# A change to a kernel

A Trainium2 kernel in Tile. Each change is traced through the code before it is run; then its result is given, and at the end why.

## The inputs

From the reference program:

~~~python
D_MODEL = 1024
BATCH = 1
SEQ = 256
DEPTH = 2
N_HEADS = 8
N_KV_HEADS = 2
HEAD_DIM = 64
Q_PER_KV = N_HEADS // N_KV_HEADS
ATTN_WIDTH = N_HEADS * HEAD_DIM
KV_WIDTH = N_KV_HEADS * HEAD_DIM
N_BRANCH = 3
CMP_LEN = 32
CMP_STRIDE = 16
CMP_HIDDEN = 128
SEL_LEN = 64
SEL_TOPK = 16
N_LOCAL_SEL = 2
WINDOW = 512
Q_BLOCK = 64
CONV_WIDTH = D_MODEL // 2
CONV_KERNEL = 31
MIX_WIDTH = ATTN_WIDTH + CONV_WIDTH
IN_WIDTH = ATTN_WIDTH + 6 * KV_WIDTH + N_HEADS * N_BRANCH + 2 * CONV_WIDTH
ROPE_THETA = 500000.0
ROPE_DIM = HEAD_DIM // 4
D_FF = 7 * D_MODEL // 2
N_EXPERTS = 8
TOP_K = 2
MOE_BLOCK = 128
EPS = 1e-6
GRID_W = 64
CTX_LEN = 256
N_MIXERS = 4
ROPE_THETA_2 = 10000.0
NEG_INF = -1e30
Q_BLOCK_2 = 128
D_FF_2 = -(-(8 * D_MODEL) // (3 * 256)) * 256
SWA_HEADS = D_MODEL // HEAD_DIM
SWA_KV_HEADS = 4
SWA_WINDOW = 128
NA_HEADS = D_MODEL // HEAD_DIM
NA_KH = 8
NA_KW = 16
NA_QCB = 16
NA_SLAB = 2 * NA_KW
POOL_WINDOWS = (2, 4, 8, 16)
POOL_GROUPS = len(POOL_WINDOWS)
def setup_inputs(seed=0):
    out = dict(first_inputs(seed))
    for name, value in second_inputs(seed + 1).items():
        if name != "x":
            out[name + "_2"] = value
    return out
def setup_inputs(seed=0):
    import zlib
    import numpy as np
    out = dict(_drawn_inputs(seed))
    spreads = {}
    factors = {'q_norm_g': 5.591,
     'k_norm_g': 4.055,
     'cmp_pos_k': 7.355,
     'conv_ln_b': 3.106,
     'b_ada_2': 6.117,
     'g_mix_2': 8.0,
     'g_ffn_2': 3.683,
     'swa_g_q_2': 8.0,
     'swa_g_k_2': 8.0,
     'swa_sink_2': 8.0,
     'na_g_q_2': 8.0,
     'na_g_k_2': 8.0,
     'na_rpb_2': 8.0}
    for name, (base, spread) in spreads.items():
        noise = np.random.default_rng([zlib.crc32(name.encode()), seed]).standard_normal(out[name].shape)
        drawn = base * np.exp(spread * noise) if base else spread * noise
        out[name] = jnp.asarray(drawn.astype(out[name].dtype))
    for name, factor in factors.items():
        out[name] = (out[name] * factor).astype(out[name].dtype)
    return out
~~~

## The kernel

This version passes the check below. Parts that the changes do not touch are left out, as marked.

~~~python
from contextlib import ExitStack
import math
import numpy as np
import concourse.bass as bass
import concourse.tile as tile
from concourse import mybir
F32 = mybir.dt.float32
F32R = mybir.dt.float32r
BF16 = mybir.dt.bfloat16
I32 = mybir.dt.int32
AF = mybir.ActivationFunctionType
OP = mybir.AluOpType
# ... lines 13 to 15 left out
S = 256
HD = 64
# ... lines 18 to 72 left out
class Net:
# ... lines 74 to 88 left out
    def acc(self, name="acc"):
        return self.ps.tile([128, 512], F32, tag="acc", bufs=4, name=name)
    def mm(self, name="mm", dt=F32):
        return self.ps.tile([128, 512], dt, tag="mm", bufs=4, name=name)
# ... lines 93 to 97 left out
        raw = (pool or self.wp).tile([128, 4, 512], F32, tag="raw", bufs=bufs or self.nraw, name="raw")
# ... lines 99 to 117 left out
        raw = self.wp.tile([128, 4, 512], F32, tag="raw", bufs=self.nraw, name=name + "_raw")
# ... lines 119 to 128 left out
        mm = self.nc.tensor.matmul
        mm(out, lh, rh, start=start, stop=False, **kw)
        mm(out, ll, rh, start=False, stop=False, **kw)
        mm(out, lh, rl, start=False, stop=stop, **kw)
# ... lines 133 to 332 left out
    def brow(self, pool, src, n, tag, bufs=1, eng=None):
# ... lines 334 to 352 left out
    def mixer1(self, l):
# ... lines 354 to 356 left out
        with ExitStack() as es:
# ... lines 358 to 399 left out
            kT = pool.tile([P, 2, 2, 2, S], F32R, name="kT")
            for t in range(2):
# ... lines 402 to 416 left out
                for br in range(2):
# ... lines 418 to 421 left out
                    nc.vector.tensor_copy(kT[:, :, :, br, t * P:(t + 1) * P],
                                          pt.bitcast(F32).rearrange("p (a b t) -> p a b t", a=2, b=2))
            yield 1
# ... lines 425 to 427 left out
            def pair(c):
                kv = c // 2
                def probs():
                    return [self.attn1_head(pool, 2 * c + j, kv, qT, kT, gt) for j in range(2)]
                def pv(heads):
                    po = self.mm("po")[:, :S]
                    q = slice(32 * c, 32 * c + 32)
                    for br in range(2):
                        pT = [self.attn1_T(pool, p[br], br) for p in heads]
                        self.pair(po, [v[:, 0, br, kv]] * 2, [z[:, 0:256] for z in pT], br == 0, False)
                        self.pair(po[:, P:], [v[:, 1, br, kv]] * 2, [z[:, 256:384] for z in pT], False, False)
                    for j in range(2):
                        o = slice(64 * j, 64 * j + 64)
                        nc.tensor.matmul(po[o], vb[q, o], pc[q, :], start=False, stop=True, tile_position=(32 * c, 64 * j))
                    self.split(mah[:, c, :], mal[:, c, :], po)
                return probs, pv
            steps(2)
            self.pipeline((pair(c) for c in range(4)), fill, self.msteps)
# ... lines 446 to 482 left out
        mm = self.nc.tensor.matmul
        mm(out, wh, xh, start=start, stop=False, **kw)
        mm(out, wh, xl, start=False, stop=False, **kw)
        mm(out, wl, xh, start=False, stop=stop, **kw)
    def pair(self, out, v, p, start, stop):
        for j in range(2):
            self.nc.tensor.matmul(out[64 * j:64 * j + 64], v[j], p[j], start=start, stop=stop, tile_position=(0, 64 * j))
# ... lines 490 to 503 left out
    def attn1_head(self, pool, h, kv, qT, kT, gt):
# ... lines 505 to 510 left out
        for t in range(2):
            w = P * (t + 1)
            sc = self.acc("sc").rearrange("p (b k) -> p b k", b=2)
            nc.tensor.matmul(sc[:, :, :w], qT[:, h, t * P:(t + 1) * P], kT[:, kv, 0, :, :w], start=True, stop=False)
# ... lines 515 to 517 left out
            nc.tensor.matmul(sc[:, :, :w], qT[:, h, t * P:(t + 1) * P], kT[:, kv, 1, :, :w], start=False, stop=True)
# ... lines 519 to 645 left out
    def conv(self, l, pool, xh, xl, parts):
# ... lines 647 to 653 left out
        for j in range(4):
# ... lines 655 to 664 left out
            yield
            if j:
                self.conv_taps(l, pool, hp, y, j - 1)
                yield
        self.conv_taps(l, pool, hp, y, 3)
        yield
# ... lines 671 to 713 left out
    def ffn1(self):
# ... lines 715 to 717 left out
        with tc.tile_pool(name="ffn1", bufs=1) as pool:
# ... lines 719 to 724 left out
            def down(s, hh, hl):
                for n in range(2):
                    w = self.slab(wd[s * 512:(s + 1) * 512, n * 512:(n + 1) * 512], 4, 512, "wd")
                    yield n
# ... lines 729 to 733 left out
            for s in range(ns):
# ... lines 735 to 738 left out
                yield 1
                su = self.slab(wu[:, c], 8, 512, "wu")
                yield 1
                self.ffn_in(xh, xl, sg, su, S, hh, hl, pool)
                yield 1
                if prev:
                    yield from down(*prev)
                prev = (s, hh, hl)
            yield from down(*prev)
# ... lines 748 to 803 left out
    def overflow(self, th, tl, pos, gate, cnt):
# ... lines 805 to 810 left out
        with tc.If(most > P):
            with tc.tile_pool(name="over", bufs=1) as pool:
                no = pool.tile([P, 1], F32, name="no")
                nc.vector.memset(no, -1.0)
                with tc.For_i(0, NE, 1) as e:
# ... lines 816 to 844 left out
                    def weights(src):
                        raw = self.load(src, pool, 1)
                        for i in range(0, 4, 2):
                            wh, wl = (pool.tile([P, 2, 512], F32R, name="ow" + y) for y in "hl")
                            self.split(wh, wl, raw[:, i:i + 2])
                            for k in range(2):
                                yield wh[:, k], wl[:, k]
# ... lines 852 to 904 left out
        nc.vector.tensor_tensor(m64(eq), m64(eq), bc(self.c["before"][:, None, :], [P, 2, 64]), op=OP.mult)
# ... lines 906 to 1040 left out
    def ada(self, pool, i, own=0):
# ... lines 1042 to 1068 left out
        for n, (s, h) in enumerate(halves):
            while len(raws) < min(n + ahead, len(halves)):
                load(*halves[len(raws)])
            yield
# ... lines 1073 to 1108 left out
    def last_tok(self, weights, f, tiles):
        for n in range(2):
            o = slice(n * 512, (n + 1) * 512)
            w = weights(o)
            for ts in (tiles,) if n == 0 else [(t,) for t in tiles]:
# ... lines 1114 to 1118 left out
                for b, t in zip(bk, ts):
                    yield o, t, b
    def proj256(self, w, xs, order, dst):
        for n in order:
            b = self.acc("pj")
            xh, xl = xs[n]
            for t in range(2):
                if t or n != order[0]:
                    yield
                o = slice(t * 128, (t + 1) * 128)
                for k in range(8):
                    self.mm3(b[:, 256 * t:256 * t + 256], xh[:, k, o], xl[:, k, o], w[k][0], w[k][1], k == 0, k == 7)
            self.nc.scalar.copy(dst[:, 2 * n:2 * n + 2].rearrange("p t h d -> p (t h d)"), b)
    def rope_axial(self, pool, v):
        nc = self.nc
        sh = [128, 2, 4, 2, 16]
        rp = self.c["rope2"].rearrange("p (t i a f) -> p t i a f", t=2, i=2, a=2)
        cb, sb = bc(rp[:, :, 0, None], sh), bc(rp[:, :, 1, None], sh)
        t1, t2 = (pool.tile(sh, F32, tag=f"rx{i}", bufs=1, name=f"rx{i}") for i in range(2))
        v6 = v.rearrange("p t h (a x f) -> p t h a x f", a=2, x=2)
        x1, x2 = v6[:, :, :, :, 0], v6[:, :, :, :, 1]
        nc.vector.tensor_tensor(t1, x1, sb, op=OP.mult)
        nc.vector.tensor_tensor(t2, x2, sb, op=OP.mult)
        nc.vector.tensor_tensor(x1, x1, cb, op=OP.mult)
        nc.vector.tensor_tensor(x2, x2, cb, op=OP.mult)
        nc.vector.tensor_tensor(x1, x1, t2, op=OP.subtract)
        nc.vector.tensor_tensor(x2, x2, t1, op=OP.add)
    @staticmethod
    def all(gen):
        for _ in gen:
            pass
    @staticmethod
    def pipeline(units, fill, steps, lead=0):
        last, n = None, 0
        for _ in range(lead):
            next(fill, None)
        u = next(units)
        while u:
            probs, pv = u
            p = probs()
            for _ in range(steps[n % len(steps)]):
                next(fill, None)
            u = next(units, None)
            if last:
                last[0](last[1])
            last = pv, p
            n += 1
        last[0](last[1])
    def heads_pv(self, pool, out, v, p, chunks, perm, first, last):
        P = 128
        for i in range(0, chunks, 2):
            z = []
            for j in range(2):
                pt = self.mm("pt")
                for k in range(2):
                    for t in range(2):
                        self.nc.tensor.transpose(pt[:, (2 * k + t) * P:(2 * k + t + 1) * P], p[j](t, i + k), perm)
                z.append(pool.tile([P, 512], F32, tag="pT", bufs=self.npT, name="pT"))
                self.copy_pT(z[-1], pt)
            for k in range(2):
                self.pair(out, [v(i + k, j) for j in range(2)], [y[:, 256 * k:256 * k + 256] for y in z], first and i + k == 0,
                          last and i + k == chunks - 1)
    def copy_pT(self, z, pt):
        self.nc.scalar.copy(z, pt)
    def swa(self, hc):
        nc, a, tc = self.nc, self.a, self.tc
        P = 128
        x = self.x
        with ExitStack() as es:
            pool = es.enter_context(tc.tile_pool(name="swa", bufs=1))
            xs = [[pool.tile([P, 8, 256], F32R, tag=z + "lc"[who], name=z) for z in ("xh", "xl")] for who in range(2)]
            for who, h in ((1, hc), (0, x)):
                self.norm_T(*xs[who], [(h, 0, self.mcol(0, who, 1), self.mcol(0, who, 0))])
            gq = self.brow(pool, a["swa_g_q_2"][0], HD, "gq")
            gk = self.brow(pool, a["swa_g_k_2"][0], HD, "gk")
            sink = self.brow(pool, a["swa_sink_2"][0], 16, "sink")
            nsink = pool.tile([P, 16], F32, name="nsink")
            nc.gpsimd.tensor_scalar(nsink, sink, -1.0, None, op0=OP.mult)
            wq = a["swa_w_qkv_2"][0]
            kk = pool.tile([P, 4, 4, HD], F32, name="kk")
            v = pool.tile([P, 4, 4, HD], F32, name="v")
            wk, w0 = (self.slab256(wq[:, o:o + 256], "wk") for o in (1024, 0))
            q0 = pool.tile([P, 4, 4, HD], F32, tag="qr", bufs=2, name="qr")
            self.all(self.proj256(wk, xs, (1,), kk))
            self.all(self.proj256(w0, xs, (1,), q0))
            self.all(self.proj256(wk, xs, (0,), kk))
            self.head_rms(pool, kk.rearrange("p t h d -> p (t h) d"), [(0, 16, gk)], eng="VV")
            self.rope_axial(pool, kk[:, 0:2])
            main, es2 = pool, ExitStack()
            pool = es2.enter_context(tc.tile_pool(name="swa_a", bufs=1))
            self.npT, self.np = 4, 12
            m = []
            q = {}
            def queries():
                for g in range(4):
                    if g == 0:
                        qr = q0
                        yield from self.proj256(w0, xs, (0,), qr)
                    else:
                        qr = main.tile([P, 4, 4, HD], F32, tag="qr", bufs=2, name="qr")
                        yield from self.proj256(self.slab256(wq[:, g * 256:(g + 1) * 256], "wq"), xs, (1, 0), qr)
                    self.head_rms(main, qr.rearrange("p t h d -> p (t h) d"), [(0, 16, gq)], eng="VP" if g else "VV")
                    self.rope_axial(main, qr[:, 0:2])
                    q[g] = keys(g), qr
                    if g == 0:
                        yield
                        yield from self.proj256(self.slab256(wq[:, 1280:1536], "wv"), xs, (1, 0), v)
            def units():
                for g in range(4):
                    while g not in q:
                        next(fill)
                    if g % 2 == 0:
                        m.append(main.tile([P, 4, 512], F32, tag="xhl" if g else "m", name="m"))
                    for c in range(2):
                        yield from pair(g, c, *q[g])
            def keys(g):
                kT = pool.tile([P, 2, 512], F32R, tag="kT", bufs=2, name="kT")
                kl = pool.tile([P, 4, 2, 2, HD], F32R, tag="kq", bufs=1, name="kl")
                self.split(kl[:, :, 0], kl[:, :, 1], bc(kk[:, :, g, None, :], [P, 4, 2, HD]))
                for i in range(2):
                    pt = self.mm("kt", F32R)
                    for t in range(4):
                        nc.tensor.transpose(pt[:, t * P:(t + 1) * P], kl[:, t, i].rearrange("p a d -> p (a d)"), self.identr)
                    nc.scalar.copy(kT[:, i], pt.bitcast(F32))
                return kT
            def pair(g, c, kT, qr):
                ql = pool.tile([P, 4, 2, 2, HD], F32R, tag="kq", bufs=1, name="ql")
                self.split(ql[:, :, :, 0], ql[:, :, :, 1], qr[:, :, 2 * c:2 * c + 2])
                qT = pool.tile([P, 2, 512], F32R, tag="qT", bufs=2, name="qT")
                for j in range(2):
                    pt = self.mm("qt", F32R)
                    for t in range(4):
                        nc.tensor.transpose(pt[:, t * P:(t + 1) * P], ql[:, t, j].rearrange("p a d -> p (a d)"), self.identr)
                    nc.scalar.copy(qT[:, j], pt.bitcast(F32))
                po = []
                for ctx in range(2):
                    def probs(ctx=ctx):
                        return [self.swa_probs(pool, 4 * g + 2 * c + j, ctx, qT[:, j], kT, sink, nsink) for j in range(2)]
                    def pv(p, ctx=ctx):
                        if not ctx:
                            po.append(self.mm("po"))
                        self.heads_pv(pool, po[0][:, 256 * ctx:256 * ctx + 256], lambda k, h: v[:, 2 * ctx + k, g],
                                      [lambda t, k, y=y: y[t][:, P * k:P * k + P] for y in p], 4 - 2 * ctx, self.ident,
                                      ctx == 0, ctx == 1)
                        if ctx:
                            nc.vector.tensor_copy(m[g // 2][:, 2 * (g % 2) + c, :], po[0])
                    yield probs, pv
            def both():
                more, n = self.ada(main, 1), 0
                for _ in queries():
                    yield
                    n += self.ratio
                    while n >= 1:
                        next(more, None)
                        n -= 1
                        yield
                yield from more
            fill = both()
            self.pipeline(units(), fill, self.steps, self.lead)
            self.all(fill)
            es2.close()
            pool = es.enter_context(tc.tile_pool(name="swa_o", bufs=1))
            m = [self.parts(pool, y, i) for i, y in enumerate(m)]
            gl = self.mod_row(pool, 0, 0, 2, "gl", 1)
            gc = self.mod_row(pool, 0, 1, 2, "gc", 1)
            f = [(h[:, k], l[:, k]) for h, l in m for k in range(h.shape[1])]
            for n, t, b in self.last_tok(lambda o: self.slab(a["swa_w_o_2"][0][:, o], 8, 512, "wo"), f, (2, 3, 0, 1)):
                self.gated_add(pool, (x, hc)[t // 2][:, t % 2, n], b, (gl, gc)[t // 2][:, n])
    def gated_add(self, pool, xs, y, g):
        nc = self.nc
        t = pool.tile([128, 512], F32, tag="ga", bufs=2, name="ga")
        nc.vector.tensor_tensor(t, y, g, op=OP.mult)
        nc.vector.tensor_tensor(xs, t, xs, op=OP.add)
    def swa_probs(self, pool, hg, ctx, q, kT, sink, nsink):
        nc = self.nc
        P = 128
        mx, sm, es = (self.small.tile([P, 2], F32, tag=f"a{i}", name=i) for i in ("mx", "sm", "es"))
        sc, p = [], []
        for t in range(2):
            if not (ctx and t):
                bank, pb = self.acc("sc"), pool.tile([P, 512], F32, tag="p", bufs=self.np, name="p")
            o = slice(256 * t, 256 * t + 256) if ctx else slice(0, 512)
            s = bank[:, o]
            p.append(pb[:, o])
            qt = q[:, (2 * ctx + t) * P:(2 * ctx + t + 1) * P]
            nc.tensor.matmul(s, qt, kT[:, 0, 256 * ctx:], start=True, stop=False)
            if not ctx:
                nc.tensor.matmul(s[:, 128 - 128 * t:256 - 128 * t], self.identb, (self.aboveb, self.belowb)[t], start=False,
                                 stop=False, skip_group_check=True)
            nc.tensor.matmul(s, qt, kT[:, 1, 256 * ctx:], start=False, stop=True)
            if not ctx:
                nc.vector.tensor_reduce(mx[:, t:t + 1], s, axis=AX.X, op=OP.max)
            sc.append(s)
        if ctx:
            nc.vector.tensor_reduce(mx, bank.rearrange("p (t k) -> p t k", t=2), axis=AX.X, op=OP.max)
        nc.vector.tensor_scalar(mx, mx, -0.125, nsink[:, hg:hg + 1], op0=OP.mult, op1=OP.min)
        for t in range(2):
            nc.scalar.activation(p[t], sc[t], AF.Exp, bias=mx[:, t:t + 1], scale=0.125, accum_out=sm[:, t:t + 1])
# ... lines 1317 to 1322 left out
    def na(self, hc):
# ... lines 1324 to 1326 left out
        with ExitStack() as es:
# ... lines 1328 to 1340 left out
            def projections():
                for g in range(4):
                    kr, qr, vr = (main.tile([P, n, 4, HD], F32, tag=nm, bufs=2, name=nm)
                                  for nm, n in (("kr", 4), ("qr", 2), ("vr", 4)))
                    for z, y, gain in ((1, kr, gk), (0, qr, gq)):
                        n = y.shape[1]
                        w = self.slab256(wq[:, z * 1024 + g * 256:z * 1024 + (g + 1) * 256], "wqk")
                        yield from self.proj256(w, xs, (1, 0)[2 - n // 2:], y)
                        self.head_rms(main, y.rearrange("p t h d -> p (t h) d"), [(0, 4 * n, gain)], eng="VP" if g else "VV")
                    qkv[g] = qr, kr, vr
                    yield
                    w = self.slab256(wq[:, 2048 + g * 256:2048 + (g + 1) * 256], "wv")
                    yield from self.proj256(w, xs, (1, 0), vr)
                    yield
            def units():
                for g in range(4):
# ... lines 1357 to 1360 left out
                    for c in range(2):
                        yield pair(g, c, *qkv[g])
            def pair(g, c, qr, kr, vr):
                nb = pool.tile([P, 2, 6, 64], F32, tag="nb", bufs=2, name="nb")
                for r in range(2):
                    for h in range(2):
                        off = rpb.offset + ((4 * g + 2 * c + h) * 15 + 5 - r) * 31 - 48
                        nc.sync.dma_start(nb[64 * r:64 * r + 64, h],
                                          bass.AP(tensor=rpb.tensor, offset=off, ap=[[1, 64], [31, 6], [1, 64]]))
                nb2 = nb.rearrange("p h m k -> p (h m) k")
                nc.gpsimd.tensor_tensor(nb2, nb2, bc(self.c["namask"][:, None, :], [P, 12, 64]), op=OP.add)
                qT = pool.tile([P, 2, 2, 256], F32R, tag="qT", bufs=2, name="qT")
                ql = pool.tile([P, 2, 2, 3, HD], F32R, tag="ql", bufs=1, name="ql")
                qs = qr[:, :, 2 * c:2 * c + 2]
                self.split(ql[:, :, :, 0], ql[:, :, :, 1], qs)
                nc.gpsimd.tensor_copy(ql[:, :, :, 2], ql[:, :, :, 0].bitcast(F32))
                for t in range(2):
                    pt = self.mm("qt", F32R)
                    for h in range(2):
                        f = ql[:, t, h].rearrange("p a d -> p (a d)")
                        for i in range(2):
                            nc.tensor.transpose(pt[:, (2 * h + i) * P:(2 * h + i + 1) * P], f[:, i * 64:i * 64 + 128],
                                                self.flipr)
                    nc.scalar.copy(qT[:, :, :, t * P:(t + 1) * P], pt.bitcast(F32).rearrange("p (h i t) -> p h i t", h=2, i=2))
                kT = pool.tile([P, 2, 512], F32R, tag="kT", bufs=2, name="kT")
                kl = pool.tile([P, 4, 2, 2, HD], F32R, tag="kl", bufs=1, name="kl")
                self.split(kl[:, :, :, 0], kl[:, :, :, 1], kr[:, :, 2 * c:2 * c + 2])
                for h in range(2):
                    pt = self.mm("kt", F32R)
                    for t in range(4):
                        nc.tensor.transpose(pt[:, t * P:(t + 1) * P], kl[:, t, h].rearrange("p a d -> p (a d)"), self.identr)
                    nc.scalar.copy(kT[:, h], pt.bitcast(F32))
                def probs():
                    return [self.na_probs(pool, qT[:, h], kT[:, h], nb[:, h]) for h in range(2)]
                def pv(p):
                    po = self.mm("po")[:, :256]
                    self.heads_pv(pool, po, lambda k, h: vr[:, k, 2 * c + h],
                                  [lambda t, k, y=y: y[t][:, P * k:P * k + P] for y in p], 4, self.c["flip"], True, True)
                    nc.vector.tensor_copy(m[g // 2][:, 2 * (g % 2) + c, :], po)
                return probs, pv
            fill = projections()
            self.pipeline(units(), fill, self.nsteps, self.nlead)
# ... lines 1403 to 1409 left out
    def na_probs(self, pool, q, kT, nb):
# ... lines 1411 to 1413 left out
        sc, p = [], []
        for t in range(2):
            s = self.acc("sc")
            p.append(pool.tile([P, 512], F32, tag="p", bufs=self.np, name="p"))
            for i in range(2):
                nc.tensor.matmul(s, q[:, i, t * P:(t + 1) * P], kT, start=i == 0, stop=i == 1)
            nc.vector.tensor_tensor(s[:, :256], s[:, :256], nb[:, 2 - 2 * t:6 - 2 * t].rearrange("p m k -> p (m k)"), op=OP.add)
            nc.vector.tensor_reduce(mx[:, t:t + 1], s, axis=AX.X, op=OP.max)
            sc.append(s)
        nc.vector.tensor_scalar(mx, mx, -1.0, None, op0=OP.mult)
        for t in range(2):
            nc.scalar.activation(p[t], sc[t], AF.Exp, bias=mx[:, t:t + 1], accum_out=sm[:, t:t + 1])
        nc.vector.reciprocal(sm, sm)
        for t in range(2):
            nc.vector.tensor_scalar(p[t], p[t], sm[:, t:t + 1], None, op0=OP.mult)
        return p
    def ffn2(self, i, hc):
        nc, a, tc = self.nc, self.a, self.tc
        P = 128
        T = 512 if hc is not None else 256
        nt = T // P
        x = self.x
        with ExitStack() as es:
            pool = es.enter_context(tc.tile_pool(name=f"ffn2{i}x", bufs=1))
            xh = pool.tile([P, 8, T], F32R, name="xh")
            xl = pool.tile([P, 8, T], F32R, name="xl")
            self.norm_T(xh, xl, [(h, 2 * who, self.mcol(i, who, 4), self.mcol(i, who, 3)) for who, h in ((0, x), (1, hc))
                                 if h is not None])
            pool = es.enter_context(tc.tile_pool(name=f"ffn2{i}", bufs=1))
            wgu, wd = a["w_gate_up_2"][i], a["w_down_2"][i]
            g = [self.brow(pool, self.mod[i, who, 5 * D:6 * D], D, f"g{who}", 1, nc.sync) for who in range(nt // 2)]
            y = pool.tile([P, nt, D], F32, name="y")
            res = lambda t, o: (x, hc)[t // 2][:, t % 2, o]
            cuts = [(c, min(512, DFF2 - c)) for c in range(0, DFF2, 512)]
            last = len(cuts) - 1
            def down(s, c, n, hh, hl):
                for o in (slice(0, 512), slice(512, 1024)):
                    w = self.slab(wd[c:c + n, o], n // P, 512, "wd")
                    yield 1
                    for t, b in enumerate(self.proj_tok(w, hh, hl, range(nt), 512)):
                        if s == 0:
                            nc.vector.tensor_copy(y[:, t, o], b)
                        else:
                            nc.vector.tensor_tensor(y[:, t, o], b, y[:, t, o], op=OP.add)
            todo = [(t, slice(o, o + 512)) for o in (0, 512) for t in range(nt)]
            def gated(s, n):
                for t, o in [todo.pop(0) for _ in range(n) if s == last and todo]:
                    self.gated_add(pool, res(t, o), y[:, t, o], g[t // 2][:, o])
            prev = []
            for s, (c, n) in enumerate(cuts):
                hh = pool.tile([P, 4, T], F32R, tag="hh", bufs=2, name="hh")
                hl = pool.tile([P, 4, T], F32R, tag="hl", bufs=2, name="hl")
                sg = self.slab(wgu[:, c:c + n], 8, n, "wg")
                yield 1
                gated(s, 3)
                su = self.slab(wgu[:, DFF2 + c:DFF2 + c + n], 8, n, "wu")
                yield 1
                gated(s, 3)
                self.ffn_in(xh, xl, sg, su, T, hh, hl, pool)
                yield 1
                gated(s, 2)
                prev.append((s, c, n, hh, hl))
                if 0 < s < last:
                    yield from down(*prev.pop(0))
            f = [(hh[:, k], hl[:, k]) for _, _, n, hh, hl in prev for k in range(n // P)]
            c = prev[0][1]
            for o, t, b in self.last_tok(lambda o: self.slab(wd[c:, o], (DFF2 - c) // P, 512, "wd"), f,
                                         (2, 3, 0, 1) if nt > 2 else (0, 1)):
                self.gated_add(pool, res(t, o), b, g[t // 2][:, o])
                if i == 1:
                    nc.sync.dma_start(self.out[0, t * P:(t + 1) * P, o], x[:, t, o])
    @staticmethod
    def weave(main, filler):
        for n in main:
            for _ in range(n):
                next(filler, None)
        for _ in filler:
            pass
    POOL = (1, 3)
    nextra = 6
# ... lines 1494 to 1500 stand in the diff
        self.setup()
        if first > 1:
            with self.tc.tile_pool(name="setup", bufs=1) as pool:
                self.setup2(pool.tile([128, 1152], F32, name="setup"))
        for st in range(first, 9):
            if st > stage or st == 4 != first:
                continue
            self.eng = nc.gpsimd if st in self.POOL else nc.vector
            if st == 1:
                self.weave(self.mixer1(0), iter(()))
            elif st == 2:
                with self.tc.tile_pool(name="ada0", bufs=1) as pool:
                    self.weave(self.ffn1(), self.ada(pool, 0, 3))
            elif st == 3 or st == first == 4:
                with self.tc.tile_pool(name="moeg", bufs=1) as pool:
                    g_row = self.brow(pool, a["ffn_norm_g"][1], D, "moe_g", 1, nc.sync)
                    if st == 3:
                        self.weave(self.mixer1(1), iter(()))
                    if stage > 3:
                        self.moe(g_row)
            elif st == 5:
                if first == 5:
                    with self.tc.tile_pool(name="ada", bufs=1) as pool:
                        self.weave(iter(()), self.ada(pool, 0))
                self.hc = self.ctx.enter_context(self.tc.tile_pool(name="ctxp", bufs=1)).tile([128, 2, D], F32, name="hc")
                nc.gpsimd.dma_start(self.hc, a["ctx_2"][0].rearrange("(t p) d -> p t d", p=128))
                self.swa(self.hc)
            elif st == 6:
                with self.tc.tile_pool(name="ada1", bufs=1) as pool:
                    self.weave(self.ffn2(0, self.hc), iter(()))
            elif st == 7:
                self.na(self.hc)
            elif st == 8:
                self.weave(self.ffn2(1, None), iter(()))
        if stage >= 8:
            return
        ov = self.out[0].rearrange("(t p) d -> p t d", p=128)
        for t in range(2):
            nc.sync.dma_start(ov[:, t], self.x[:, t])
def body(tc, args, out, stage=99, first=1):
    with ExitStack() as ctx:
        Net(tc, ctx, args, out).run(stage, first)
_INS = ["x", "positions", "attn_norm_g", "ffn_norm_g", "w_in", "w_out", "q_norm_g", "k_norm_g", "cmp_pos_k", "cmp_w1_k",
        "cmp_w2_k", "cmp_pos_v", "cmp_w1_v", "cmp_w2_v", "conv_w", "conv_b", "conv_ln_g", "conv_ln_b", "ffn_w_gate",
        "ffn_w_up", "ffn_w_down", "moe_router", "moe_w_gate", "moe_w_up", "moe_w_down", "c_2", "ctx_2", "c_ctx_2",
        "w_ada_2", "b_ada_2", "g_mix_2", "g_ffn_2", "w_gate_up_2", "w_down_2", "swa_w_qkv_2", "swa_g_q_2",
        "swa_g_k_2", "swa_sink_2", "swa_w_o_2", "na_w_qkv_2", "na_g_q_2", "na_g_k_2", "na_rpb_2", "na_w_o_2"]
def kernel(**inputs):
    import concourse.bacc as bacc
    from concourse.bass_utils import run_bass_kernel_spmd
    nc = bacc.Bacc("TRN2", target_bir_lowering=False, num_devices=1)
    arrays, args = {}, {}
    for name in _INS + ["consts"]:
        v = np.ascontiguousarray(CONSTS if name == "consts" else inputs[name])
        arrays[f"in_{name}_dram"] = v
        args[name] = nc.dram_tensor(f"in_{name}_dram", v.shape, mybir.dt.from_np(v.dtype), kind="ExternalInput").ap()
    out = nc.dram_tensor("out_0_dram", (1, S, D), F32, kind="ExternalOutput").ap()
    with tile.TileContext(nc) as tc:
        body(tc, args, out)
    r = run_bass_kernel_spmd(nc, [arrays], core_ids=[0])
    return r.results[0]["out_0_dram"]
~~~

## The check

Each version is built for the chip and then run in the instruction-level simulator with its race detector on. The run must end, and the outputs must be finite and agree with the reference within bounds. A version can fail by a data race, a semaphore race, a deadlock, NaN or inf, wrong values, a read of memory that it has not written, or a refusal by the build. The simulator fills memory that was never written with NaN and refuses most reads of bytes that still belong to an earlier tile. Tile gives a tile its slot at its first write; tiles of one tag take their slots in the order in which the code first writes them, while other ready work may be reordered; a deadlock over slots is found when the kernel is built.

## Change 1, to the kernel above

~~~diff
--- before.py
+++ after.py
@@ -1494,7 +1494,7 @@
     steps, ratio = (9, 3, 3, 0, 4, 3, 1, 1, 4, 3, 3, 2, 2, 2, 2, 2), 0.7
     pre, msteps = (0, 6, 0), (1, 1, 1, 1)
     nsteps = (7, 6, 6, 6, 6, 6, 0, 0)
-    lead, nlead = 0, 0
+    lead, nlead = 14, 0
     def run(self, stage=99, first=1):
         nc, a = self.nc, self.a
         self.nraw, self.nhi = 3, 5
~~~

### Trace

1. The diff has one hunk. `lead, nlead = 0, 0` becomes `lead, nlead = 14, 0`. In `swa`, `self.pipeline(units(), fill, self.steps, self.lead)` therefore calls `next(fill, None)` 14 times before `u = next(units)`. No shape, tag or operand changes. Among what moves is the trace order of tiles under `qr` (2 slots), `kT` (2), `kq` (1), `mm` (4) and `acc` (4). `na` still has lead 0.

2. Count the yields of `queries()`. `proj256` with one order entry yields once, and with two it yields three times. Group 0 gives y1, then `q[0] = keys(0)`, then y2, then the v projection with y3 to y5. Group 1 gives y6 to y8, group 2 y9 to y11, group 3 y12 to y14. `keys(1)` runs on the resume after y8, `keys(2)` after y11, `keys(3)` after y14.

3. Count the calls on `both()` with ratio 0.7. The calls that reach y1 to y9 are 1, 2, 4, 6, 7, 9, 11, 12 and 14; the others step `ada`. After the lead, `keys(0)` and `keys(1)` are traced. The third `qr` tile has been requested but not written, because its first write is the `scalar.copy` after the t=1 half, which comes after y9.

4. Does the lead alone already break `qr`? No: q0 and group 1's `qr` fill its two slots, and kT0 and kT1 fill `kT`. So the next filler calls decide.

5. `next(units)` then traces the setup of pair(0,0), and `probs()` of unit 0 follows. `steps[0]` is 9, so calls 15 to 23 come next. Call 15 steps `ada`, and call 16 reaches y10 and writes the third `qr`. At call 17 n is about 1.0, so rounding may shift the count by one call. On the slower branch y11 is at call 18, y12 at 19 (with `keys(2)` traced), y13 at 21 and y14 at 23.

6. `next(units)` now returns ctx 1 of pair(0,0), which needs no new setup. Iteration 1 traces its probs, and `steps[1]` is 3, so calls 24 to 26 follow. Call 24 resumes after y14 and traces the end of group 3 and `keys(3)`. Only then does `u = next(units)` trace pair(0,1): its `ql` split from q0, and its `qt` tiles.

7. How did the old order fare? With lead 0, `while g not in q` consumes two calls, and 9 and 3 more end at call 14, which is y9. Pair(0,1) was set up there, before the third `qr` write at call 16 and before `keys(2)`. The old steps kept the third `qr` tile and kT2 within the two-slot budget.

8. Is the early third `qr` write itself a closed cycle? It waits for q0's release, whose last reader is the pair(0,1) split. That split needs the single `kq` slot after kl2 and kl3. Each kl is split from `kk`, independently of `qr`, and is freed once its transposes land in `mm` tiles. If `mm` has slots, the split can be pulled ahead, since other ready work may be reordered. This link does not close by itself.

9. Now `kT`. `keys(2)` makes kT2, which needs kT0's slot. The readers of kT0 include the probs of pair(0,1), through `kT[:, 0, 256 * ctx:]`. So both `nc.scalar.copy(kT[:, i], pt.bitcast(F32))` of `keys(2)` wait, and its two `mm` tiles stay live. `keys(3)` makes kT3, which comes after kT2 and needs kT1, read by the group 1 pairs. Its two `mm` tiles also stay live.

10. That is 2 + 2 = 4 `mm` tiles against `bufs=4`. The next `mm` tile of the attention path in code order is `self.mm("qt", F32R)` of pair(0,1). Its transposes have no slot, so qT(0,1) is never made, its probs never run, kT0 is never released, and the copies that would free `mm` never start. Tiles of one tag are first written in code order, so `qt` cannot overtake the four `kt` tiles. Even unit 0's `pv`, with its `po` and `pt` tiles, is traced after that setup and queues behind them.

11. Does rounding at call 17 rescue this? The other branch only reaches y14 sooner, so `keys(3)` still precedes call 26.

12. The `acc` tag adds pressure: group 3's two `pj` banks cannot be copied until group 1's `qr` is released by pair(1,1). The left-out `head_rms` and `ada` bodies can add waits but cannot free kT0.

13. Forecast: the cycle kT0, qT(0,1), `mm`, the copy into kT2 holds on every schedule and is found when the kernel is built. No race or wrong value can come earlier, because nothing runs.

Verdict before the run: it deadlocks (chance of passing: 4 in 100).

### Result

The version deadlocked.

~~~text
DeadlockException: Deadlock detected!
Tile qr_16737 (needed by I-16873, InstTensorCopy from kernel.py::1131) is waiting for a slot of tag 'qr' (without tag= or offset=, a tile's tag is its name) of pool 'swa' (bufs=2); all of that tag's slots are held by qr_16150, qr_16562.
Tile kT_16959 (needed by I-16968, InstTensorCopy from kernel.py::1242) is waiting for a slot of tag 'kT' (without tag= or offset=, a tile's tag is its name) of pool 'swa_a' (bufs=2); all of that tag's slots are held by kT_16408, kT_16721.
Tile ql_17220 (needed by I-17221, InstActivation from kernel.py::134) is waiting for a slot of tag 'kq' of pool 'swa_a' (bufs=1); all of that tag's slots are held by kl_17171.
Tile sc_17085 (needed by I-17087, InstMatmult from kernel.py::1304) is waiting for a slot of tag 'acc' of pool 'psum' (bufs=4); all of that tag's slots are held by pj_16748, pj_16874, pj_16986, pj_17049.
Tile raw_17205 (needed by I-17206, InstDMACopy from kernel.py::100) is waiting for a slot of tag 'raw' (without tag= or offset=, a tile's tag is its name) of pool 'weights' (bufs=3); all of that tag's slots are held by raw_17022, raw_17056, raw_17197.
Tile kt_17180 (needed by I-17181, InstMatmult from kernel.py::1241) is waiting for a slot of tag 'mm' of pool 'psum' (bufs=4); all of that tag's slots are held by ada_17011, kt_16963, kt_16969, kt_17174.
If the tiles on a line above must be live at the same time, raise bufs= for their tag or give some of them another tag.
  line 1558, in kernel: with tile.TileContext(nc) as tc:
~~~

## Trying a fix

Steps 6 and 10 found it: kT_16959 with kt_16963, kt_16969 and kt_17174 is that early key work. But ada_17011 takes the fourth `mm` slot, so kt_17180 waits, kl_17171 keeps `kq`, and ql_17220 stops before any `qt`. Pair(0,1) must be set up before qr_16737's copy.

~~~diff
--- before.py
+++ after.py
@@ -1492,5 +1492,5 @@
     POOL = (1, 3)
     nextra = 6
-    steps, ratio = (9, 3, 3, 0, 4, 3, 1, 1, 4, 3, 3, 2, 2, 2, 2, 2), 0.7
+    steps, ratio = (0, 0, 3, 0, 4, 3, 1, 1, 4, 3, 3, 2, 2, 2, 2, 2), 0.7
     pre, msteps = (0, 6, 0), (1, 1, 1, 1)
     nsteps = (7, 6, 6, 6, 6, 6, 0, 0)
~~~

The lead stays at 14. The passing kernel made 2 + 9 + 3 = 14 filler calls before pair(0,1); now 14 + 0 + 0 precede it, and every later call falls where it did. Thus `ql` reads q0 before the third `qr` copy and `keys(2)`. New is that group 2's first `pj` holds one `acc` bank while unit 0's scores are traced, leaving three that `Exp` frees. Left-out `ada` lines are a small remaining risk. Chance of passing: 90 in 100.

The patched version passed the check.

The run confirms that the cycle is gone with `lead` kept at 14; the patched version was not run on a chip. The patch cures the fault for the check. It drops the 9 and 3 filler calls behind the probs of the first two units, so that 14 calls, and not the change's 26, precede the setup of pair(0,1). "Pair(0,1) must be set up before qr_16737's copy" is too strong: step 8 shows that this link does not close alone.

## Why change 1 failed

The deciding rule comes from Tile's ordering: tiles of one tag are first written in code order, so a consumer that needs a tile of a tag cannot take it before the producers traced ahead of it under that tag, even where the consumer would free the slot that they wait for. Before the change, the calls were spread so that pair(0,1) was traced ahead of `keys(2)` and `keys(3)`.

On a chip. The build stops while the instructions are being ordered, so no program exists and nothing reaches a chip.

The trace in hindsight. Steps 5 to 10 decided it; the yield and call counts (y9 at 14, y14 at 23, `keys(3)` by 24) recount correctly. Step 9 says of `keys(3)`: "Its two `mm` tiles also stay live". Only one of them had a slot. Step 10's "2 + 2 = 4 `mm` tiles" were three kt tiles and an `ada` tile, and its "Its transposes have no slot" comes too late, because pair(0,1) already stopped at its `ql`. Step 8's condition, that kl3 is freed, was not met. Step 12 counted only "group 3's two `pj` banks" and called it "pressure"; group 2's two completed all four, so a score tile of pair(0,0)'s ctx 1, which also reads kT0, was blocked too. Step 11's "only reaches y14 sooner" is false: without an `ada` step at call 17, y11 comes at 17 and the `ada` step at 18, so y12 is still at 19 and y14 at 23; its conclusion about `keys(3)` stands. Why the `ada` tile stayed live rests on left-out lines.

To carry over. When a filler generator is advanced further before its consumer starts, list in trace order every tile of each shared tag it creates, the other filler's tiles included, and check that the consumer which frees the oldest slot is not queued, directly or through another tag, behind tiles that take up all of a tag's slots and cannot be freed until it runs.
